# A change to a kernel

A Trainium2 kernel in raw Bass. Each change is traced through the code before it is run; then its result is given, and at the end why.

## The inputs

From the reference program:

~~~python
D_MODEL = 2048
BATCH = 1
SEQ = 256
DEPTH = 2
N_MIXERS = 2
N_ATTN_LAYERS = (DEPTH + 1) // 2
N_REC_LAYERS = DEPTH // 2
N_HEADS = 16
HEAD_DIM = D_MODEL // N_HEADS
MOBA_BLOCK = 256
MOBA_TOPK = 3
Q_CHUNK = 32
NUM_BUCKETS = 32
MAX_DISTANCE = 4096
D_RNN = D_MODEL
N_GATE_BLOCKS = 16
GATE_BLOCK = D_RNN // N_GATE_BLOCKS
CONV_WIDTH = 4
LRU_C = 8.0
D_FF = 4 * D_MODEL
EPS = 1e-6
kernel_name = "moba_rglru_interleaved_trunk"
_drawn_inputs = setup_inputs
def setup_inputs(seed: int = 0) -> dict:
    key = jax.random.key(seed)
    ks = jax.random.split(key, 20)
    f32 = jnp.float32
    nrm = lambda k, shape, s: jax.random.normal(k, shape, f32) * s
    u = jax.random.uniform(ks[13], (N_REC_LAYERS, D_RNN), f32, 0.9, 0.999)
    a0 = u ** (1.0 / LRU_C)
    lam = jnp.log(a0) - jnp.log1p(-a0)
    return {
        "x": nrm(ks[0], (BATCH, SEQ, D_MODEL), 1.0),
        "rel_bias": nrm(ks[1], (NUM_BUCKETS, N_HEADS), 0.5),
        "mix_norm": 1.0 + nrm(ks[2], (DEPTH, D_MODEL), 0.02),
        "mlp_norm": 1.0 + nrm(ks[3], (DEPTH, D_MODEL), 0.02),
        "final_norm": 1.0 + nrm(ks[4], (D_MODEL,), 0.02),
        "attn_w_qkv": nrm(ks[5], (N_ATTN_LAYERS, D_MODEL, 3 * N_HEADS * HEAD_DIM), D_MODEL ** -0.5),
        "attn_w_o": nrm(ks[6], (N_ATTN_LAYERS, N_HEADS * HEAD_DIM, D_MODEL), D_MODEL ** -0.5),
        "rec_w_in": nrm(ks[7], (N_REC_LAYERS, D_MODEL, 2 * D_RNN), D_MODEL ** -0.5),
        "rec_conv_w": nrm(ks[8], (N_REC_LAYERS, CONV_WIDTH, D_RNN), CONV_WIDTH ** -0.5),
        "rec_conv_b": nrm(ks[9], (N_REC_LAYERS, D_RNN), 0.01),
        "rec_w_rg": nrm(ks[10], (N_REC_LAYERS, N_GATE_BLOCKS, GATE_BLOCK, GATE_BLOCK), GATE_BLOCK ** -0.5),
        "rec_b_rg": nrm(ks[11], (N_REC_LAYERS, D_RNN), 0.01),
        "rec_w_ig": nrm(ks[12], (N_REC_LAYERS, N_GATE_BLOCKS, GATE_BLOCK, GATE_BLOCK), GATE_BLOCK ** -0.5),
        "rec_b_ig": nrm(ks[14], (N_REC_LAYERS, D_RNN), 0.01),
        "rec_lambda": lam,
        "rec_w_out": nrm(ks[15], (N_REC_LAYERS, D_RNN, D_MODEL), D_RNN ** -0.5),
        "mlp_w1": nrm(ks[16], (DEPTH, D_MODEL, D_FF), D_MODEL ** -0.5),
        "mlp_w2": nrm(ks[17], (DEPTH, D_FF, D_MODEL), D_FF ** -0.5),
    }
def setup_inputs(seed=0):
    import zlib
    import numpy as np
    out = dict(_drawn_inputs(seed))
    spreads = {}
    factors = {'mix_norm': 3.576,
     'final_norm': 23.732,
     'rec_conv_b': 19.404,
     'rec_b_rg': 169.377,
     'rec_b_ig': 31.142,
     'mlp_norm': 5.136}
    for name, (base, spread) in spreads.items():
        noise = np.random.default_rng([zlib.crc32(name.encode()), seed]).standard_normal(out[name].shape)
        drawn = base * np.exp(spread * noise) if base else spread * noise
        out[name] = __import__('jax').numpy.asarray(drawn.astype(out[name].dtype))
    for name, factor in factors.items():
        out[name] = (out[name] * factor).astype(out[name].dtype)
    return out
~~~

## The kernel

This version passes the check below. Parts that the changes do not touch are left out, as marked.

~~~python
import math
from contextlib import ExitStack
import numpy as np
import concourse.bass as bass
from concourse import mybir
P = 128
SEQ, D, HEADS, HD, DFF = 256, 2048, 16, 128, 8192
TT = SEQ // P
NB = 512
KT = D // P
UNITS = D // NB
PIECE_KT = 2
PPU = KT // PIECE_KT
CHUNK_KT = 4
CPU_ = KT // CHUNK_KT
RAW_SLOTS = 4
HL_SLOTS = 4
AHEAD = 3
QUARTERS = DFF // D
GH = NB // HD
CONV = 4
EPS = 1e-6
SCALE = HD ** -0.5
MASKED = -1e30
# ... lines 25 to 31 stand in the diff
    exact = BUCKETS // 2
    n = np.arange(SEQ)
    nf = np.maximum(n, exact).astype(np.float32)
    large = exact + (np.log(nf / np.float32(exact)) / np.float32(math.log(MAX_DISTANCE / exact))
# ... lines 36 to 39 left out
def count_uses():
    read, fulls = [0] * 8, [0] * 8
    uses = {}
    def part(keys, iterations=1):
        here, here_full = [0] * 8, [0] * 8
        for key, bank, accumulator in keys:
# ... lines 46 to 48 left out
        for key, bank, _ in keys:
# ... lines 50 to 54 left out
    def acc(key, bank):
# ... lines 56 to 75 left out
    def qkv(name, attn):
# ... lines 77 to 92 left out
PARTS = [("qkv0", 3, 1), ("qkv", 3, HEADS // GH - 1), ("o", UNITS, 1), ("mlp0", 2 * UNITS, QUARTERS),
         ("xr0", 1, 1), ("rec", 2, UNITS - 1), ("gate3", 1, 1), ("out", UNITS, 1),
         ("mlp1", 2 * UNITS, QUARTERS)]
PIECE0, PIECES = {}, 0
for _name, _units, _times in PARTS:
    PIECE0[_name] = PIECES
    PIECES += _units * _times * PPU
PER_LOOP = {name: units * PPU if times > 1 else 0 for name, units, times in PARTS}
SPLIT0 = {"x0": (0, 0), "attn": (8, 2), "attn3": (14, 0), "o": (16, 0), "mlp0": (24, 8), "x1": (56, 0),
          "": (64, 1), "3": (67, 0), "out": (68, 0), "mlp1": (76, 8)}
# ... lines 103 to 126 stand in the diff
    ALU, ACT, AX = mybir.AluOpType, mybir.ActivationFunctionType, mybir.AxisListType
    ctx = ExitStack()
    ctx.enter_context(nc.allow_non_contiguous_dma(reason="the small relative-bias table, once"))
    def sb(name, shape, dt=f32):
        return ctx.enter_context(nc.sbuf_tensor(name, shape, dt))
    def sem(name):
        return ctx.enter_context(nc.semaphore(name))
    xs = sb("xs", [P, TT, D])
    xT_hi, xT_lo = (sb(f"xT_{w}", [P, KT, SEQ], f32r) for w in ("hi", "lo"))
    hT_hi, hT_lo = (sb(f"hT_{w}", [P, KT, SEQ], f32r) for w in ("hi", "lo"))
# ... lines 137 to 141 left out
    vecs = sb("vecs", [P, NVEC, KT])
    gvec = sb("gvec", [P, NVEC - GV0, GH])
    poly = sb("poly", [P, 5, KT])
# ... lines 145 to 147 left out
    rstd = sb("rstd", [P, 5, TT])
    stat = sb("stat", [P, 3, GH, TT])
    eps = sb("eps", [P, 1])
    rbT = sb("rbT", [HEADS, BUCKETS])
    by_dist = sb("by_dist", [HEADS, 384])
    rows96 = sb("rows96", [96, 2, P])
# ... lines 154 to 161 left out
    PAD = CONV - 1
    xpad, xc = tile_of(0, GH, PAD + SEQ), tile_of(1040, GH, SEQ)
    t_r, t_i, e_a, root = (tile_of(2064 + 1024 * n, GH, SEQ) for n in range(4))
    g_t, g_2 = tile_of(6160, GH, SEQ), tile_of(7184, GH, SEQ)
    gate_w = tile_of(8208, 2 * GH, P)
    gain = tile_of(0, D)
    bank = [ctx.enter_context(nc.psum_tensor(f"bank{b}", [P, NB], f32)) for b in range(8)]
# ... lines 169 to 173 left out
    x_loaded = [sem(f"x_loaded{b}") for b in range(UNITS)]
    vecs_loaded = sem("vecs_loaded")
# ... lines 176 to 179 left out
    bias_loaded = sem("bias_loaded")
# ... lines 181 to 183 left out
    used = sem("used")
# ... lines 185 to 189 left out
    sums_ready = sem("sums_ready")
    ssum_ready = sem("ssum_ready")
    rms_ready = sem("rms_ready")
    rstd_ready = sem("rstd_ready")
    vecs_ready = sem("vecs_ready")
    expl_ready = sem("expl_ready")
    min_ready = sem("min_ready")
# ... lines 197 to 200 left out
    root_done = sem("root_done")
    g_poly_done = sem("g_poly_done")
    g_tanh_done = sem("g_tanh_done")
# ... lines 204 to 210 stand in the diff
    pool_order = sem("pool_order")
    def number(entry, i):
        return entry[0] + (entry[1] * i if entry[1] else 0)
    def of(key):
        return bank[USES[key][0]]
    def full(eng, key, i=0):
        b, _, _, n, step = USES[key]
        eng.wait_ge(bank_full[b], number((n + 1, step), i))
    def taken(eng, key, i=0):
        b, n, step, _, _ = USES[key]
        eng.wait_ge(bank_read[b], number((n + 1, step), i))
    def free(pe, key, i=0):
# ... lines 223 to 225 left out
    def piece_no(part, j, i, more=0):
        return number((PIECE0[part] + j + more, PER_LOOP[part]), i)
# ... lines 228 to 231 left out
    class Order:
# ... lines 233 to 241 left out
        def link(self, ins):
            self.n += 1
            ins.then_inc(self.done, 1)
            self.eng.wait_ge(self.done, number((self.base + self.n, self.step), self.i))
    block = ctx.enter_context(nc.Block())
    @block.sync
    def _(sp):
        def chunk(part, j, i, src):
            c = PIECE0[part] // 2 + j
# ... lines 251 to 270 stand in the diff
                    unit(part, u, i, mlp_w1[layer], i * D + u * NB)
                for u in range(UNITS):
                    unit(part, UNITS + u, i, mlp_w2[layer], u * NB, q=i)
        mlp_loads("mlp0", 0)
        unit("xr0", 0, 0, rec_w_in[0], 0)
        with sp.Fori(0, UNITS - 1) as i:
# ... lines 277 to 287 stand in the diff
    @block.gpsimd
    def _(pool):
        order = Order(pool, pool_order)
        order.link(pool.memset(ident[:, :], 0.0))
# ... lines 292 to 295 left out
        for b, first, end in bucket_runs():
            last = pool.tensor_copy(by_dist[:, SEQ - end:SEQ - first],
                                    rbT[:, b:b + 1].to_broadcast([HEADS, end - first]))
        last.then_inc(dist_ready, 1)
# ... lines 300 to 303 left out
        pool.dma_start(bias, bass.AP(dist_dram.tensor, P - 1, [[384 - 1, P], [384 * P, HEADS], [1, SEQ]]))\
            .then_inc(bias_loaded, 16)
# ... lines 306 to 315 left out
        pool.dma_start(gain, bass.AP(final_norm.tensor, 0, [[0, P], [1, D]])).then_inc(gain_loaded, 16)
    @block.scalar
    def _(act):
        order = Order(act, act_order)
        def split_hi(part, j, i):
            p = PIECE0[part] + j
            if part == "mlp1" and isinstance(i, int) and j >= PER_LOOP[part]:
                return
            c = p // 2
            if p % 2 == 0:
                act.wait_ge(raw_full[c % RAW_SLOTS],
                            number((16 * (c // RAW_SLOTS + 1), 2 * PER_LOOP[part]), i))
            if p >= HL_SLOTS:
                act.wait_ge(used, piece_no(part, j, i, 1 - HL_SLOTS))
            k = p % 2 * PIECE_KT
            act.activation(w_hi[:, p % HL_SLOTS, :, :], raw[:, c % RAW_SLOTS, k:k + PIECE_KT, :], ACT.Copy)\
               .then_inc(hi_split, 1)
        def evacuate(part, u, key, norm, i, to):
            act.wait_ge(used, piece_no(part, (u + 1) * PPU, i))
            act.wait_ge(rstd_ready, norm + 1)
            for t in range(TT):
                reads(act.activation(to[:, t, :], of((*key, t))[:, :], ACT.Copy,
                                     scale=rstd[:, norm, t:t + 1]), (*key, t))
        def hi_gained(key, r, vec, i=0):
            full(act, key, i)
            for kk in range(2):
                k = 2 * r + kk
                last = act.activation(xT_hi[:, k, :], of(key)[:, kk * SEQ:(kk + 1) * SEQ], ACT.Copy,
                                      scale=vecs[:, vec, k:k + 1])
            last.then_inc(hi_taken, 1)
        def sum_squares(norm, b):
            for t in range(TT):
                n = (norm * UNITS + b) * TT + t
                if n:
                    act.wait_ge(sums_ready, n)
                act.activation(junk[:, :], xs[:, t, b * NB:(b + 1) * NB], ACT.Square,
                               accum_out=sums[:, norm, t, b:b + 1]).then_inc(sums_ready, 1)
        def root_mean(norm):
# ... lines 354 to 376 stand in the diff
                if what == "E":
                    act.wait_ge(logits_ready, number((HEAD0[name][0] + h + 1, HEAD0[name][1]), i))
                    for t, (a, b) in enumerate(((0, P), (P, 384))):
                        last = act.activation(probs[:, h, a:b], probs[:, h, a:b], ACT.Exp,
                                              bias=stat[:, 0, h, t:t + 1], accum_out=stat[:, 1, h, t:t + 1])
                    last.then_inc(exp_done, 1)
                if what == "C":
                    full(act, (name, "PT", h), i)
                    reads(act.activation(probsT[:, h, :], of((name, "PT", h))[:, 0:384], ACT.Copy),
                          (name, "PT", h))
                if what == "A":
# ... lines 388 to 390 left out
                    act.activation(hT_hi[:, bass.ds(g * GH + 2 * h, 2), :],
                                   of(key)[:, :].rearrange("p (a b) -> p a b", a=2), ACT.Copy)\
                       .then_inc(hi_taken, 1)
# ... lines 394 to 400 stand in the diff
                if t == 2 * PPU - 1:
                    evacuate(part, 1, (part, "k"), 0, i, nat[:, 1, :, :])
                if t == 3 * PPU - 1:
                    evacuate(part, 2, (part, "v"), 0, i, V)
        qkv_part("qkv0", 0)
        with act.Fori(0, HEADS // GH - 1) as i:
            qkv_part("qkv", i)
        def after_block(name, u, norm, vec):
            for r in (2 * u, 2 * u + 1):
                hi_gained((name, "xT", r), r, vec)
            sum_squares(norm, u)
        def projection(name, norm, vec, steps):
# ... lines 413 to 420 stand in the diff
        def mlp_quarter(part, i, norm_after, final):
            for t in range(2 * UNITS * PPU):
                split_hi(part, t + AHEAD, i)
                u, k = divmod(t, PPU)
                if k == PPU - 1 and u < UNITS:
                    taken(act, (part, "w1", u, 1), i)
                    act.activation(nat[:, u % 2, :, :], nat[:, u % 2, :, :], ACT.Square).then_inc(squared, 1)
                if k == 2 and 1 <= u <= UNITS:
                    for r in range(2):
                        key = (part, "hT", u - 1, r)
                        full(act, key, i)
                        act.activation(hT_hi[:, 4 * (u - 1) + 2 * r:4 * (u - 1) + 2 * r + 2, :],
                                       of(key)[:, :].rearrange("p (a b) -> p a b", a=2), ACT.Copy)\
                           .then_inc(hi_taken, 1)
                if final and k == 1 and u > UNITS:
                    taken(act, (part, "w2", u - 1 - UNITS, 1), i)
                    sum_squares(norm_after, u - 1 - UNITS)
# ... lines 438 to 456 left out
        def rec_steps(steps, tail, i):
            for step in steps:
# ... lines 459 to 464 left out
                if step == "tanh_r":
                    for c in range(GH):
                        full(act, ("ri" + tail, c), i)
                        last = act.activation(t_r[:, c, :], of(("ri" + tail, c))[:, 0:SEQ], ACT.Tanh,
                                              scale=0.5, bias=gv(V_BR, c))
                    order.link(last)
                if step == "tanh_i":
                    for c in range(GH):
                        reads(act.activation(t_i[:, c, :], of(("ri" + tail, c))[:, SEQ:2 * SEQ], ACT.Tanh,
                                             scale=0.5, bias=gv(V_BI, c)), ("ri" + tail, c))
                if step == "exp":
                    for c in range(GH):
                        last = act.activation(e_a[:, c, :], t_r[:, c, :], ACT.Exp, scale=gv(V_L4, c),
                                              bias=gv(V_L4, c))
                    last.then_inc(exp_a_done, 1)
                if step == "tanh_a":
                    for c in range(GH):
                        last = act.activation(t_r[:, c, :], t_r[:, c, :], ACT.Tanh, scale=gv(V_L2, c),
                                              bias=gv(V_L2, c))
                    last.then_inc(tanh_a_done, 1)
                if step == "sqrt":
                    act.wait_ge(tanh_a_done, number((GROUP0[tail][0] + 1, GROUP0[tail][1]), i))
                    act.activation(root[:, :, :], t_r[:, :, :], ACT.Sqrt, scale=-1.0).then_inc(root_done, 1)
                if step == "gate":
                    part = "gate3" if tail else "rec"
                    evacuate(part, 0, ("gate" + tail,), 2, i, nat[:, 1, :, :])
                if step == "g_copy":
                    for r in range(2):
                        full(act, ("gT" + tail, r), i)
                        act.activation(g_t[:, 2 * r:2 * r + 2, :],
                                       of(("gT" + tail, r))[:, :].rearrange("p (a b) -> p a b", a=2), ACT.Copy)
                if step == "g_square":
# ... lines 497 to 503 stand in the diff
                if step == "y_hi":
                    act.wait_ge(y_ready, number((GROUP0[tail][0] + 1, GROUP0[tail][1]), i))
                    g = UNITS - 1 if tail else i
                    act.activation(hT_hi[:, bass.ds(g * GH, GH), :], g_t[:, :, :], ACT.Copy)\
                       .then_inc(hi_taken, 1)
        with act.Fori(0, UNITS - 1) as i:
            order.enter(REC_LINKS_ACT, i)
            for t in range(2 * PPU):
                split_hi("rec", t + AHEAD, i)
# ... lines 513 to 515 left out
            order.leave(UNITS - 1)
        for t in range(PPU):
            split_hi("gate3", t + AHEAD, 0)
# ... lines 519 to 527 stand in the diff
        def split_lo(part, j, i):
            p = PIECE0[part] + j
            if part == "mlp1" and isinstance(i, int) and j >= PER_LOOP[part]:
                return
            k = p % 2 * PIECE_KT
            dve.wait_ge(hi_split, piece_no(part, j, i, 1))
            dve.tensor_tensor(w_lo[:, p % HL_SLOTS, :, :], raw[:, p // 2 % RAW_SLOTS, k:k + PIECE_KT, :],
                              w_hi[:, p % HL_SLOTS, :, :].bitcast(f32), ALU.subtract).then_inc(lo_split, 1)
        def lo_gained(key, r, vec, split, i=0):
            dve.wait_ge(hi_taken, split + 1)
            for kk in range(2):
                k = 2 * r + kk
                last = dve.scalar_tensor_tensor(xT_lo[:, k, :], of(key)[:, kk * SEQ:(kk + 1) * SEQ],
                                                vecs[:, vec, k:k + 1], xT_hi[:, k, :].bitcast(f32),
                                                ALU.mult, ALU.subtract)
            reads(last, key)
# ... lines 544 to 546 left out
                                    hT_hi[:, k, :].bitcast(f32), ALU.subtract), key)
        def inverse_rms(norm):
            dve.wait_ge(sums_ready, TT * UNITS * (norm + 1))
# ... lines 550 to 557 stand in the diff
        dve.memset(eps[:, :], EPS)
        for n in range(2):
            full(dve, ("vecs", n))
            ins = dve.tensor_copy(vecs[:, 6 * n:6 * n + 6, :],
                                  of(("vecs", n))[:, 0:96].rearrange("p (a b) -> p a b", a=6))
            reads(ins, ("vecs", n))
# ... lines 564 to 591 stand in the diff
            for step in steps:
                what, h = step[0], int(step[1])
                parts = ((0, P), (P, 384))
                if what == "L":
                    key = (name, "S", h)
                    full(dve, key, i)
                    dve.scalar_tensor_tensor(probs[:, h, 0:P], of(key)[:, 0:P], SCALE,
                                             bias[:, g * GH + h, P:SEQ], ALU.mult, ALU.add)
                    ins = dve.scalar_tensor_tensor(probs[:, h, P:384], of(key)[:, P:384], SCALE,
                                                   bias[:, g * GH + h, :], ALU.mult, ALU.add)
                    reads(ins, key)
                    taken(dve, key, i)
                    for t, (a, b) in enumerate(parts):
                        last = dve.tensor_reduce(stat[:, 0, h, t:t + 1], probs[:, h, a:b], AX.X, ALU.max,
                                                 negate=True)
                    last.then_inc(logits_ready, 1)
                if what == "N":
                    dve.wait_ge(exp_done, number((HEAD0[name][0] + h + 1, HEAD0[name][1]), i))
                    order.link(dve.reciprocal(stat[:, 2, h, :], stat[:, 1, h, :]))
                    for t, (a, b) in enumerate(parts):
                        last = dve.tensor_scalar(probs[:, h, a:b], probs[:, h, a:b], stat[:, 2, h, t:t + 1],
                                                 None, ALU.mult)
                    last.then_inc(probs_ready, 1)
# ... lines 615 to 619 left out
                full(dve, (*key, r), i)
                reads(dve.tensor_copy(to[:, 2 * r:2 * r + 2, :],
                                      of((*key, r))[:, :].rearrange("p (a b) -> p a b", a=2)), (*key, r))
# ... lines 623 to 635 stand in the diff
            order.leave(HEADS // GH - 1)
        def projection(name, norm, vec, steps):
# ... lines 638 to 654 stand in the diff
                if k == 2 and 1 <= u <= UNITS:
                    for r in range(2):
                        n = 2 * (u - 1) + r
                        lo_plain((part, "hT", u - 1, r), slice(2 * n, 2 * n + 2),
                                 number((SPLIT0[part][0] + n + 1, SPLIT0[part][1]), i), i)
                if k == PPU - 1 and u < UNITS:
                    dve.wait_ge(used, piece_no(part, (u + 1) * PPU, i))
                    dve.wait_ge(rstd_ready, norm + 1)
                    for b in range(TT):
                        key = (part, "w1", u, b)
# ... lines 665 to 675 stand in the diff
        for r in range(4):
            lo_x1(r)
        for t in range(PPU):
            split_lo("xr0", t + AHEAD, 0)
# ... lines 680 to 682 left out
            if t == 2:
                dve.memset(xpad[:, :, 0:PAD], 0.0)
                inverse_rms(2)
        def gv(vec, c):
            return gvec[:, vec - GV0, c:c + 1]
        def rec_steps(steps, tail, i):
            g = UNITS - 1 if tail else i
            n = GROUP0[tail]
            for step in steps:
                if step == "conv0":
                    order.link(dve.tensor_copy(gvec[:, :, :], vecs[:, GV0:NVEC, bass.ds(g * GH, GH)]))
                    taken(dve, ("xrT" + tail, 1), i)
                    for c in range(GH):
                        last = dve.tensor_scalar(xc[:, c, :], xpad[:, c, PAD:], gv(V_W0 + PAD, c), gv(V_CB, c),
                                                 ALU.mult, ALU.add)
                    order.link(last)
                if step in ("conv1", "conv2", "conv3"):
                    j = PAD - int(step[4])
                    for c in range(GH):
                        last = dve.scalar_tensor_tensor(xc[:, c, :], xpad[:, c, j:j + SEQ], gv(V_W0 + j, c),
# ... lines 703 to 705 left out
                    else:
                        last.then_inc(conv_done, 1)
# ... lines 708 to 711 left out
                if step == "a":
                    dve.wait_ge(root_done, number((n[0] + 1, n[1]), i))
                    order.link(dve.scalar_tensor_tensor(t_r[:, :, :], e_a[:, :, :], 1.0, t_r[:, :, :],
                                                        ALU.add, ALU.mult))
                    order.link(dve.tensor_scalar(t_r[:, :, :], t_r[:, :, :], 1.0, None, ALU.add))
                if step == "b":
                    order.link(dve.scalar_tensor_tensor(e_a[:, :, :], e_a[:, :, :], 1.0, root[:, :, :],
                                                        ALU.add, ALU.mult))
                    order.link(dve.tensor_tensor(e_a[:, :, :], e_a[:, :, :], t_i[:, :, :], ALU.mult))
                if step == "scan":
                    for c in range(GH):
                        last = dve.tensor_tensor_scan(root[:, c, :], t_r[:, c, :], e_a[:, c, :], 0.0,
                                                      ALU.mult, ALU.add)
# ... lines 725 to 732 stand in the diff
                                                        ALU.add, ALU.mult))
                if step == "y":
                    dve.scalar_tensor_tensor(g_t[:, :, :], root[:, :, :], 0.25, g_t[:, :, :],
                                             ALU.mult, ALU.mult).then_inc(y_ready, 1)
                if step == "y_lo":
                    dve.wait_ge(hi_taken, number((SPLIT0[tail][0] + 1, SPLIT0[tail][1]), i))
                    dve.tensor_tensor(hT_lo[:, bass.ds(g * GH, GH), :], g_t[:, :, :],
                                      hT_hi[:, bass.ds(g * GH, GH), :].bitcast(f32), ALU.subtract)\
                       .then_inc(y_split, 1)
        with dve.Fori(0, UNITS - 1) as i:
            order.enter(REC_LINKS_DVE, i)
            for t in range(2 * PPU):
                split_lo("rec", t + AHEAD, i)
                rec_steps(REC_STEPS["dve"].get(t, []), "", i)
            order.leave(UNITS - 1)
        for t in range(PPU):
            split_lo("gate3", t + AHEAD, 0)
            rec_steps(REC_STEPS["dve"].get(t, []), "3", 0)
# ... lines 751 to 768 stand in the diff
            if before:
                before(k0)
            pe.wait_ge(lo_split, piece_no(part, j, i, 1))
            hi, lo = lhs
            for kk in range(PIECE_KT):
                k = k0 * PIECE_KT + kk
                wh, wl = w_hi[:, p % HL_SLOTS, kk, :], w_lo[:, p % HL_SLOTS, kk, :]
                for t in range(TT):
                    o, rows = of((*key, t))[:, :], slice(t * P, (t + 1) * P)
                    pe.matmul(o, hi[:, k, rows], wh, start=k == 0, stop=False)
                    pe.matmul(o, hi[:, k, rows], wl, start=False, stop=False)
                    last = pe.matmul(o, lo[:, k, rows], wh, start=False, stop=k == KT - 1)
            last.then_inc(used, 1)
        def x_block(key, r):
            free(pe, key)
            for kk in range(2):
                for t in range(TT):
                    k = 2 * r + kk
                    last = pe.transpose(of(key)[:, kk * SEQ + t * P:kk * SEQ + (t + 1) * P],
                                        xs[:, t, k * P:(k + 1) * P], ident[:, :])
            fills(last, key)
        def nat_block(key, slot, i):
            for r in range(2):
                free(pe, (*key, r), i)
                for kk in range(2):
                    for t in range(TT):
                        k = 2 * r + kk
                        last = pe.transpose(of((*key, r))[:, kk * SEQ + t * P:kk * SEQ + (t + 1) * P],
                                            nat[:, slot, t, k * P:(k + 1) * P], ident[:, :])
# ... lines 798 to 810 stand in the diff
                key = (name, {"S": "S", "T": "PT", "V": "PV"}[what], h)
                o = of(key)
                free(pe, key, i)
# ... lines 814 to 816 left out
                if what == "T":
                    pe.wait_ge(probs_ready, number((HEAD0[name][0] + h + 1, HEAD0[name][1]), i))
                    for n in range(3):
                        last = pe.transpose(o[:, n * P:(n + 1) * P], probs[:, h, n * P:(n + 1) * P], ident[:, :])
                    fills(last, key)
                if what == "V":
                    for n in range(2):
                        head = 2 * h + n
                        taken(pe, (name, "PT", head), i)
                        cols = slice(head * HD, (head + 1) * HD)
                        pe.matmul(o[:, n * SEQ:(n + 1) * SEQ], V[:, 0, cols], probsT[:, head, 0:SEQ],
                                  start=True, stop=False)
                        last = pe.matmul(o[:, n * SEQ + P:(n + 1) * SEQ], V[:, 1, cols],
                                         probsT[:, head, SEQ:384], start=False, stop=True)
                    fills(last, key)
        def qkv_part(part, i, before=None):
            for t in range(3 * PPU):
                u = t // PPU
# ... lines 835 to 840 stand in the diff
                if t == 2 * PPU + 2:
                    taken(pe, (part, "k", 1), i)
                    nat_block((part, "kT"), 1, i)
        qkv_part("qkv0", 0, lambda k: taken(pe, ("x0", k)))
        with pe.Fori(0, HEADS // GH - 1) as i:
# ... lines 846 to 857 stand in the diff
                x_block((name, "xT", r), r)
        def o_left(k):
            if k >= PPU - 2:
                taken(pe, ("attn3", "PV", k - (PPU - 2)))
            elif k == 0:
                taken(pe, ("attn", "PV", 1), HEADS // GH - 2)
                taken(pe, ("attn", "PV", 0), HEADS // GH - 2)
# ... lines 865 to 940 left out
~~~

## The check

Each version is built for the chip and then run in the instruction-level simulator with its race detector on. The run must end, and the outputs must be finite and agree with the reference within bounds. A version can fail by a data race, a semaphore race, a deadlock, NaN or inf, wrong values, a read of memory that it has not written, or a refusal by the build. The simulator fills memory that was never written with NaN and refuses most reads of bytes that still belong to an earlier tile. The race detector takes semaphore waits and drains, with what follows from them, as order. Queue order serves between TensorE's matmuls and transposes, except in the row-tile case below; on another engine it does not order a compute instruction's write after an earlier compute instruction's read, whatever the distance. It also counts as data races, when nothing orders them, two engines on one PSUM bank and 32-partition quadrant, reads included; two matmuls from different row tiles of one tiling mode into one bank and quadrant; and two Pool instructions in which different Q7 cores both read or both write the same 16 partitions, the cores being counted from each operand's start partition. A wait on an engine's compute instruction covers its earlier compute instructions. Most reads of SBUF or PSUM bytes last written under another tensor's name are refused, padding included.

## Change 1, to the kernel above

~~~diff
--- before.py
+++ after.py
@@ -25,7 +25,7 @@
 BUCKETS, MAX_DISTANCE = 32, 4096
 GELU_C = math.sqrt(2.0 / math.pi)
 GELU_K = 0.044715
-(V_MIX0, V_MLP0, V_MIX1, V_MLP1, V_CB, V_BR, V_BI, V_LAM, V_W0) = range(9)
+(V_MIX0, V_MIX1, V_MLP0, V_MLP1, V_CB, V_BR, V_BI, V_LAM, V_W0) = range(9)
 V_L2, V_L4, NVEC = 12, 13, 14
 GV0 = V_CB
 def bucket_runs():
@@ -103,24 +103,28 @@
 SQUARED0 = {"mlp0": (0, 4), "mlp1": (16, 4)}
 HEAD0 = {"attn": (0, 4), "attn3": (12, 0)}
 GROUP0 = {"": (0, 1), "3": (3, 0)}
-REC_LINKS_DVE, REC_LINKS_ACT = 12, 1
+REC_LINKS_DVE, REC_LINKS_ACT = 11, 1
 LOOP_STEPS = {
     "pe": {0: ["S0", "S1"], 2: ["S2", "S3"], 8: ["T0", "T1"], 9: ["T2", "T3"], 11: ["V0"], 12: ["V1"]},
     "act": {2: ["E0"], 3: ["E1"], 4: ["E2"], 5: ["E3"], 9: ["C0", "C1"], 10: ["C2", "C3"], 12: ["A0"], 13: ["A1"]},
     "dve": {1: ["L0"], 2: ["L1"], 3: ["L2"], 4: ["L3"], 5: ["N0", "N1"], 6: ["N2", "N3"], 12: ["A0"], 13: ["A1"]},
 }
 TAIL_STEPS = {
-    "pe": {-1: ["S0", "S1"], 0: ["S2", "S3"], 2: ["T0", "T1"], 3: ["T2", "T3"], 4: ["V0"], 5: ["V1"]},
-    "act": {0: ["E0"], 1: ["E1", "E2"], 2: ["E3", "C0", "C1"], 3: ["C2", "C3"], 4: ["A0"], 5: ["A1"]},
-    "dve": {0: ["L0", "L1", "L2"], 1: ["L3", "N0", "N1"], 2: ["N2", "N3"], 4: ["A0"], 5: ["A1"]},
+    "pe": {-1: ["S0", "S1"], 0: ["S2", "S3"], 4: ["T0", "T1"], 6: ["T2", "T3"], 7: ["V0"], 8: ["V1"]},
+    "act": {1: ["E0"], 2: ["E1"], 3: ["E2"], 4: ["E3"], 5: ["C0", "C1"], 7: ["C2", "C3"], 8: ["A0"], 9: ["A1"]},
+    "dve": {0: ["L0"], 1: ["L1"], 2: ["L2"], 3: ["L3", "N0"], 4: ["N1"], 5: ["N2", "N3"], 8: ["A0"], 9: ["A1"]},
 }
 REC_STEPS = {
-    "pe": {1: ["xrT"], 5: ["ri"], 10: ["gT"]},
-    "act": {1: ["pad"], 5: ["tanh_r"], 6: ["tanh_i"], 7: ["gate", "exp"], 8: ["tanh_a"], 9: ["sqrt"],
-            10: ["g_copy"], 11: ["g_square"], 12: ["g_tanh"], 13: ["y_hi"]},
-    "dve": {2: ["conv0"], 3: ["conv1"], 4: ["conv2"], 5: ["conv3"], 8: ["u"], 9: ["a"], 10: ["b"],
-            11: ["g_poly", "scan"], 12: ["gelu"], 13: ["y", "y_lo"]},
+    "pe": {0: ["xrT"], 5: ["ri"], 9: ["gT"]},
+    "act": {0: ["pad"], 5: ["tanh_r"], 6: ["tanh_i"], 7: ["exp"], 8: ["gate", "tanh_a"], 9: ["sqrt"],
+            10: ["g_copy"], 11: ["g_square"], 13: ["g_tanh"], 15: ["y_hi"]},
+    "dve": {1: ["conv0"], 2: ["conv1"], 3: ["conv2"], 4: ["conv3"], 8: ["u"], 10: ["a"], 11: ["b"],
+            12: ["g_poly", "scan"], 14: ["gelu", "y"], 15: ["y_lo"]},
 }
+SPAN = PPU - 2
+PROJECTION = [(u, k) for u in (0, 1) for k in range(SPAN)] + [(u, k) for u in (0, 1) for k in range(SPAN, PPU)] + \
+    [(u, k) for u in range(2, UNITS) for k in range(PPU)]
+DONE = [PROJECTION.index((u, PPU - 1)) for u in range(UNITS)]
 def trunk(nc, x, rel_bias, mix_norm, mlp_norm, final_norm, attn_w_qkv, attn_w_o, rec_w_in, rec_conv_w,
           rec_conv_b, rec_w_rg, rec_b_rg, rec_w_ig, rec_b_ig, rec_lambda, rec_w_out, mlp_w1, mlp_w2, out):
     f32, f32r, bf16 = mybir.dt.float32, mybir.dt.float32r, mybir.dt.bfloat16
@@ -204,7 +208,8 @@
     y_ready = sem("y_ready")
     y_split = sem("y_split")
     gain_loaded = sem("gain_loaded")
-    y_out = sem("y_out")
+    y_out = [sem(f"y_out{b}") for b in range(UNITS)]
+    gained = sem("gained")
     stored = sem("stored")
     act_order = sem("act_order")
     dve_order = sem("dve_order")
@@ -251,20 +256,28 @@
             if c >= RAW_SLOTS:
                 sp.wait_ge(lo_split, piece_no(part, 2 * j, i, 2 - 2 * RAW_SLOTS))
             sp.dma_start(raw[:, c % RAW_SLOTS, :, :], src).then_inc(raw_full[c % RAW_SLOTS], 16)
-        def unit(part, u, i, w, col, q=None):
+        def unit(part, u, i, w, col, q=None, between=None):
             w = w.rearrange("(q c k p) n -> q c p k n", c=CPU_, k=CHUNK_KT, p=P)
             for c in range(CPU_):
                 chunk(part, u * CPU_ + c, i, w[0 if q is None else q, c, :, :, bass.ds(col, NB)])
-        for b in range(UNITS):
+                if between:
+                    between(c)
+        def load_x(b):
             sp.dma_start(xs[:, :, b * NB:(b + 1) * NB], x_rows[:, :, b * NB:(b + 1) * NB])\
               .then_inc(x_loaded[b], 16)
+        def projection_loads(part, w):
+            for t in range(0, UNITS * PPU, 2):
+                u, k = PROJECTION[t]
+                chunk(part, t // 2, 0, w.rearrange("(c k p) n -> c p k n", k=CHUNK_KT, p=P)
+                      [k // 2, :, :, u * NB:(u + 1) * NB])
+        load_x(0)
+        load_x(1)
         for n in range(3):
-            unit("qkv0", n, 0, attn_w_qkv[0], n * D)
+            unit("qkv0", n, 0, attn_w_qkv[0], n * D, between=(lambda c: c < 2 and load_x(2 + c)) if n == 0 else None)
         with sp.Fori(0, HEADS // GH - 1) as i:
             for n in range(3):
                 unit("qkv", n, i, attn_w_qkv[0], i * NB + (n * D + NB))
-        for u in range(UNITS):
-            unit("o", u, 0, attn_w_o[0], u * NB)
+        projection_loads("o", attn_w_o[0])
         def mlp_loads(part, layer):
             with sp.Fori(0, QUARTERS) as i:
                 for u in range(UNITS):
@@ -277,11 +290,10 @@
             unit("rec", 0, i, rec_w_in[0], i * NB + D)
             unit("rec", 1, i, rec_w_in[0], i * NB + NB)
         unit("gate3", 0, 0, rec_w_in[0], D + (UNITS - 1) * NB)
-        for u in range(UNITS):
-            unit("out", u, 0, rec_w_out[0], u * NB)
+        projection_loads("out", rec_w_out[0])
         mlp_loads("mlp1", 1)
-        for b in range(UNITS):
-            sp.wait_ge(y_out, b + 1)
+        for b in (3, 0, 2, 1):
+            sp.wait_ge(y_out[b], 1)
             sp.dma_start(out_rows[:, :, b * NB:(b + 1) * NB], xs[:, :, b * NB:(b + 1) * NB])\
               .then_inc(stored, 16)
         sp.wait_ge(stored, 16 * UNITS)
@@ -354,23 +366,30 @@
             act.wait_ge(ssum_ready, norm + 1)
             act.activation(rms[:, norm, :], ssum[:, norm, :], ACT.Sqrt, scale=1.0 / D, bias=eps[:, :])\
                .then_inc(rms_ready, 1)
-        rows = [mix_norm[0], mlp_norm[0], mix_norm[1], mlp_norm[1], rec_conv_b[0], rec_b_rg[0],
-                rec_b_ig[0], rec_lambda[0]] + [rec_conv_w[0, j] for j in range(CONV)]
-        for n, v in enumerate(rows):
-            act.dma_start(rows96[n % 6 * KT:(n % 6 + 1) * KT, n // 6, :], v.rearrange("(c p) -> c p", p=P))\
+        act.dma_start(rows96[0:32, 0, :], mix_norm.rearrange("l (c p) -> (l c) p", p=P)).then_inc(vecs_loaded, 16)
+        act.dma_start(rows96[32:64, 0, :], mlp_norm.rearrange("l (c p) -> (l c) p", p=P)).then_inc(vecs_loaded, 16)
+        for n, v in ((4, rec_conv_b), (5, rec_b_rg), (6, rec_b_ig), (7, rec_lambda)):
+            act.dma_start(rows96[n % 6 * KT:(n % 6 + 1) * KT, n // 6, :], v[0].rearrange("(c p) -> c p", p=P))\
                .then_inc(vecs_loaded, 16)
+        act.dma_start(rows96[32:96, 1, :], rec_conv_w[0].rearrange("j (c p) -> (j c) p", p=P))\
+           .then_inc(vecs_loaded, 16)
         act.dma_start(rbT[:, :], rel_bias.rearrange("b h -> h b")).then_inc(rb_loaded, 16)
         act.wait_ge(vecs_ready, 1)
-        for r in range(KT // 2):
+        for r in range(4):
             hi_gained(("x0", r), r, V_MIX0)
-        for j in range(AHEAD):
-            split_hi("qkv0", j, 0)
-        for b in range(UNITS):
-            act.wait_ge(x_loaded[b], 16)
-            sum_squares(0, b)
-        root_mean(0)
-        act.wait_ge(min_ready, 1)
-        act.activation(poly[:, 1, :], poly[:, 0, :], ACT.Exp).then_inc(expl_ready, 1)
+            if r < AHEAD:
+                split_hi("qkv0", r, 0)
+        def start_steps(t):
+            if t < 2:
+                for r in (4 + 2 * t, 5 + 2 * t):
+                    hi_gained(("x0", r), r, V_MIX0)
+            if 2 <= t < 2 + UNITS:
+                act.wait_ge(x_loaded[t - 2], 16)
+                sum_squares(0, t - 2)
+            if t == 6:
+                root_mean(0)
+                act.wait_ge(min_ready, 1)
+                act.activation(poly[:, 1, :], poly[:, 0, :], ACT.Exp).then_inc(expl_ready, 1)
         def attention_steps(steps, name, i):
             for step in steps:
                 what, h = step[0], int(step[1])
@@ -394,7 +413,9 @@
         def qkv_part(part, i):
             for t in range(3 * PPU):
                 split_hi(part, t + AHEAD, i)
-                if part == "qkv":
+                if part == "qkv0":
+                    start_steps(t)
+                else:
                     attention_steps(LOOP_STEPS["act"].get(t, []), "attn", i)
                 if t == PPU - 1:
                     evacuate(part, 0, (part, "q"), 0, i, nat[:, 0, :, :])
@@ -413,8 +434,8 @@
             for t in range(UNITS * PPU):
                 split_hi(name, t + AHEAD, 0)
                 steps(t)
-                if t % PPU == 2 and t > PPU:
-                    after_block(name, t // PPU - 1, norm, vec)
+                if t - 3 in DONE:
+                    after_block(name, DONE.index(t - 3), norm, vec)
             after_block(name, UNITS - 1, norm, vec)
             root_mean(norm)
         projection("o", 1, V_MLP0, lambda t: attention_steps(TAIL_STEPS["act"].get(t, []), "attn3", 0))
@@ -497,7 +518,7 @@
                     for r in range(2):
                         reads(act.activation(g_2[:, 2 * r:2 * r + 2, :],
                                              of(("gT" + tail, r))[:, :].rearrange("p (a b) -> p a b", a=2),
-                                             ACT.Square), ("gT" + tail, r))
+                                             ACT.Square, scale=math.sqrt(GELU_K)), ("gT" + tail, r))
                 if step == "g_tanh":
                     act.wait_ge(g_poly_done, number((GROUP0[tail][0] + 1, GROUP0[tail][1]), i))
                     act.activation(g_2[:, :, :], g_2[:, :, :], ACT.Tanh, scale=GELU_C).then_inc(g_tanh_done, 1)
@@ -519,9 +540,17 @@
             rec_steps(REC_STEPS["act"].get(t, []), "3", 0)
         projection("out", 3, V_MLP1, lambda t: rec_steps(REC_STEPS["act"].get(t + PPU, []), "3", 0))
         mlp("mlp1", 4)
+        act.activation(poly[:, 0, 0:1], eps[:, :], ACT.Sqrt)
         taken(act, ("mlp1", "w2", UNITS - 1, 1), QUARTERS - 1)
         sum_squares(4, UNITS - 1)
         root_mean(4)
+        act.wait_ge(rstd_ready, 5)
+        act.wait_ge(gained, UNITS - 1)
+        for b in (0, 1):
+            for t in range(TT):
+                last = act.activation(xs[:, t, b * NB:(b + 1) * NB], xs[:, t, b * NB:(b + 1) * NB], ACT.Copy,
+                                      scale=rstd[:, 4, t:t + 1])
+            last.then_inc(y_out[b], 1)
     @block.vector
     def _(dve):
         order = Order(dve, dve_order)
@@ -550,8 +579,8 @@
             dve.reduce_sum(ssum[:, norm, :], sums[:, norm, :, :], AX.X).then_inc(ssum_ready, 1)
             dve.wait_ge(rms_ready, norm + 1)
             dve.reciprocal(rstd[:, norm, :], rms[:, norm, :]).then_inc(rstd_ready, 1)
-        def add_to_x(part, u, key, b, i):
-            dve.wait_ge(used, piece_no(part, (u + 1) * PPU, i))
+        def add_to_x(part, pieces, key, b, i):
+            dve.wait_ge(used, piece_no(part, pieces, i))
             for t in range(TT):
                 reads(dve.tensor_tensor(xs[:, t, b * NB:(b + 1) * NB], of((*key, t))[:, :],
                                         xs[:, t, b * NB:(b + 1) * NB], ALU.add), (*key, t))
@@ -564,28 +593,36 @@
         taken(dve, ("vecs", 1))
         dve.tensor_scalar(vecs[:, V_BR:V_BI + 1, :], vecs[:, V_BR:V_BI + 1, :], 0.5, None, ALU.mult)\
            .then_inc(vecs_ready, 1)
-        for r in range(KT // 2):
+        def lo_x0(r):
             lo_gained(("x0", r), r, V_MIX0, SPLIT0["x0"][0] + r)
-        for j in range(AHEAD):
-            split_lo("qkv0", j, 0)
-        inverse_rms(0)
+        for r in range(4):
+            lo_x0(r)
+            if r < AHEAD:
+                split_lo("qkv0", r, 0)
         lam, low, e, z, z2, p = vecs[:, V_LAM, :], poly[:, 0, :], poly[:, 1, :], poly[:, 2, :], \
             poly[:, 3, :], poly[:, 4, :]
-        order.link(dve.tensor_scalar(z, lam, -1.0, None, ALU.mult))
-        dve.tensor_tensor(low, lam, z, ALU.min).then_inc(min_ready, 1)
-        dve.wait_ge(expl_ready, 1)
-        order.link(dve.tensor_scalar(z, e, 2.0, None, ALU.add))
-        order.link(dve.reciprocal(p, z))
-        order.link(dve.tensor_tensor(z, e, p, ALU.mult))
-        order.link(dve.tensor_tensor(z2, z, z, ALU.mult))
-        order.link(dve.tensor_scalar(p, z2, 1.0 / 17, None, ALU.mult))
-        for n in range(7, 0, -1):
-            order.link(dve.scalar_tensor_tensor(p, p, 1.0 / (2 * n + 1), z2, ALU.add, ALU.mult))
-        order.link(dve.scalar_tensor_tensor(p, p, 1.0, z, ALU.add, ALU.mult))
-        order.link(dve.tensor_scalar(low, lam, 0.0, 2.0, ALU.min, ALU.mult))
-        order.link(dve.scalar_tensor_tensor(vecs[:, V_L2, :], p, -4.0, low, ALU.mult, ALU.add))
-        order.link(dve.tensor_scalar(vecs[:, V_L4, :], vecs[:, V_L2, :], 2.0, None, ALU.mult))
-        dve.wait_ge(bias_loaded, 16)
+        def start_steps(t):
+            if t < 2:
+                lo_x0(4 + 2 * t)
+                lo_x0(5 + 2 * t)
+            if t == 4:
+                order.link(dve.tensor_scalar(z, lam, -1.0, None, ALU.mult))
+                dve.tensor_tensor(low, lam, z, ALU.min).then_inc(min_ready, 1)
+            if t == 6:
+                inverse_rms(0)
+            if t == PPU:
+                dve.wait_ge(expl_ready, 1)
+                order.link(dve.tensor_scalar(z, e, 2.0, None, ALU.add))
+                order.link(dve.reciprocal(p, z))
+                order.link(dve.tensor_tensor(z, e, p, ALU.mult))
+                order.link(dve.tensor_tensor(z2, z, z, ALU.mult))
+                order.link(dve.tensor_scalar(p, z2, 1.0 / 17, None, ALU.mult))
+                for n in range(7, 0, -1):
+                    order.link(dve.scalar_tensor_tensor(p, p, 1.0 / (2 * n + 1), z2, ALU.add, ALU.mult))
+                order.link(dve.scalar_tensor_tensor(p, p, 1.0, z, ALU.add, ALU.mult))
+                order.link(dve.tensor_scalar(low, lam, 0.0, 2.0, ALU.min, ALU.mult))
+                order.link(dve.scalar_tensor_tensor(vecs[:, V_L2, :], p, -4.0, low, ALU.mult, ALU.add))
+                order.link(dve.tensor_scalar(vecs[:, V_L4, :], vecs[:, V_L2, :], 2.0, None, ALU.mult))
         def attention_steps(steps, name, i):
             split = SPLIT0[name]
             g = i if name == "attn" else HEADS // GH - 1
@@ -623,13 +660,16 @@
         def qkv_part(part, i):
             for t in range(3 * PPU):
                 split_lo(part, t + AHEAD, i)
-                if part == "qkv":
+                if part == "qkv0":
+                    start_steps(t)
+                else:
                     attention_steps(LOOP_STEPS["dve"].get(t, []), "attn", i)
                 if t == 2 * PPU - 2:
                     copy_heads((part, "qT"), qT, i)
                 if t == 2 * PPU + 3:
                     copy_heads((part, "kT"), kT, i)
         qkv_part("qkv0", 0)
+        dve.wait_ge(bias_loaded, 16)
         with dve.Fori(0, HEADS // GH - 1) as i:
             order.enter(GH, i)
             qkv_part("qkv", i)
@@ -638,17 +678,18 @@
             for t in range(UNITS * PPU):
                 split_lo(name, t + AHEAD, 0)
                 steps(t)
-                u, k = divmod(t, PPU)
-                if k == 2 and u:
-                    for r in (2 * u - 2, 2 * u - 1):
+                if t - 3 in DONE:
+                    u = DONE.index(t - 3)
+                    for r in (2 * u, 2 * u + 1):
                         lo_gained((name, "xT", r), r, vec, SPLIT0[name][0] + r)
-                if k == PPU - 1:
-                    add_to_x(name, u, (name, "acc", u), u, 0)
+                if t in DONE:
+                    u = DONE.index(t)
+                    add_to_x(name, t + 1, (name, "acc", u), u, 0)
             for r in (KT // 2 - 2, KT // 2 - 1):
                 lo_gained((name, "xT", r), r, vec, SPLIT0[name][0] + r)
             inverse_rms(norm)
         projection("o", 1, V_MLP0, lambda t: attention_steps(TAIL_STEPS["dve"].get(t, []), "attn3", 0))
-        def mlp_quarter(part, norm, i):
+        def mlp_quarter(part, norm, i, final=False):
             for t in range(2 * UNITS * PPU):
                 split_lo(part, t + AHEAD, i)
                 u, k = divmod(t, PPU)
@@ -665,11 +706,19 @@
                         reads(dve.tensor_scalar(nat[:, u % 2, b, :], of(key)[:, :], rstd[:, norm, b:b + 1],
                                                 0.0, ALU.mult, ALU.max), key)
                 if k == PPU - 1 and u >= UNITS:
-                    add_to_x(part, u, (part, "w2", u - UNITS), u - UNITS, i)
+                    add_to_x(part, t + 1, (part, "w2", u - UNITS), u - UNITS, i)
+                if final and k == 3 and u > UNITS:
+                    b = u - 1 - UNITS
+                    dve.wait_ge(gain_loaded, 16)
+                    dve.wait_ge(sums_ready, (4 * UNITS + b + 1) * TT)
+                    for n in range(TT):
+                        last = dve.tensor_tensor(xs[:, n, b * NB:(b + 1) * NB], xs[:, n, b * NB:(b + 1) * NB],
+                                                 gain[:, b * NB:(b + 1) * NB], ALU.mult)
+                    last.then_inc(gained, 1)
         def mlp(part, norm):
             with dve.Fori(0, QUARTERS - 1) as i:
                 mlp_quarter(part, norm, i)
-            mlp_quarter(part, norm, QUARTERS - 1)
+            mlp_quarter(part, norm, QUARTERS - 1, part == "mlp1")
         mlp("mlp0", 1)
         def lo_x1(r):
             lo_gained(("x1", r), r, V_MIX1, SPLIT0["x1"][0] + r)
@@ -725,8 +774,8 @@
                     order.link(last)
                 if step == "g_poly":
                     taken(dve, ("gT" + tail, 1), i)
-                    order.link(dve.tensor_scalar(g_2[:, :, :], g_2[:, :, :], GELU_K, 1.0, ALU.mult, ALU.add))
-                    dve.tensor_tensor(g_2[:, :, :], g_2[:, :, :], g_t[:, :, :], ALU.mult).then_inc(g_poly_done, 1)
+                    dve.scalar_tensor_tensor(g_2[:, :, :], g_2[:, :, :], 1.0, g_t[:, :, :], ALU.add, ALU.mult)\
+                       .then_inc(g_poly_done, 1)
                 if step == "gelu":
                     dve.wait_ge(g_tanh_done, number((n[0] + 1, n[1]), i))
                     order.link(dve.scalar_tensor_tensor(g_t[:, :, :], g_2[:, :, :], 1.0, g_t[:, :, :],
@@ -751,18 +800,21 @@
         projection("out", 3, V_MLP1, lambda t: rec_steps(REC_STEPS["dve"].get(t + PPU, []), "3", 0))
         mlp("mlp1", 3)
         inverse_rms(4)
-        dve.wait_ge(gain_loaded, 16)
         dve.wait_ge(rstd_ready, 5)
-        for b in range(UNITS):
-            cols = slice(b * NB, (b + 1) * NB)
-            for t in range(TT):
-                last = dve.scalar_tensor_tensor(xs[:, t, cols], xs[:, t, cols], rstd[:, 4, t:t + 1],
-                                                gain[:, cols], ALU.mult, ALU.mult)
-            last.then_inc(y_out, 1)
+        b = UNITS - 1
+        for t in range(TT):
+            last = dve.scalar_tensor_tensor(xs[:, t, b * NB:], xs[:, t, b * NB:], rstd[:, 4, t:t + 1],
+                                            gain[:, b * NB:], ALU.mult, ALU.mult)
+        last.then_inc(y_out[b], 1)
+        dve.wait_ge(gained, UNITS - 1)
+        for t in range(TT):
+            last = dve.tensor_scalar(xs[:, t, 2 * NB:3 * NB], xs[:, t, 2 * NB:3 * NB], rstd[:, 4, t:t + 1],
+                                     None, ALU.mult)
+        last.then_inc(y_out[2], 1)
     @block.tensor
     def _(pe):
-        def piece(part, j, i, key, lhs, before=None):
-            p, k0 = PIECE0[part] + j, j % PPU
+        def piece(part, j, i, key, lhs, before=None, k0=None):
+            p, k0 = PIECE0[part] + j, j % PPU if k0 is None else k0
             if k0 == 0:
                 for t in range(TT):
                     free(pe, (*key, t), i)
@@ -798,13 +850,14 @@
                 fills(last, (*key, r))
         xT, hT = (xT_hi, xT_lo), (hT_hi, hT_lo)
         pe.wait_ge(ident_ready, 1)
-        pe.wait_ge(vecs_loaded, 16 * 12)
+        pe.wait_ge(vecs_loaded, 16 * 7)
         for n in range(2):
             fills(pe.transpose(of(("vecs", n))[:, 0:96], rows96[:, n, :], ident[0:96, 0:96]), ("vecs", n))
-        for r in range(KT // 2):
-            if r % 2 == 0:
-                pe.wait_ge(x_loaded[r // 2], 16)
-            x_block(("x0", r), r)
+        def x0_blocks(first, end):
+            for r in range(first, end):
+                pe.wait_ge(x_loaded[r * 2 * P // NB], 16)
+                x_block(("x0", r), r)
+        x0_blocks(0, 4)
         def attention_steps(steps, name, i):
             for step in steps:
                 what, h = step[0], int(step[1])
@@ -835,6 +888,8 @@
                 piece(part, t, i, (part, "qkv"[u]), xT, before if u == 0 else None)
                 if part == "qkv":
                     attention_steps(LOOP_STEPS["pe"].get(t, []), "attn", i)
+                elif t < 2:
+                    x0_blocks(4 + 2 * t, 6 + 2 * t)
                 if t == 2 * PPU - 3:
                     taken(pe, (part, "q", 1), i)
                     nat_block((part, "qT"), 0, i)
@@ -846,12 +901,13 @@
             qkv_part("qkv", i)
         def projection(name, steps, before):
             for t in range(UNITS * PPU):
-                u, k = divmod(t, PPU)
-                piece(name, t, 0, (name, "acc", u), hT, before if u == 0 else None)
+                u, k = PROJECTION[t]
+                piece(name, t, 0, (name, "acc", u), hT, before if u == 0 else None, k)
                 steps(t)
-                if k == 1 and u:
-                    taken(pe, (name, "acc", u - 1, 1))
-                    for r in (2 * u - 2, 2 * u - 1):
+                if t - 2 in DONE:
+                    u = DONE.index(t - 2)
+                    taken(pe, (name, "acc", u, 1))
+                    for r in (2 * u, 2 * u + 1):
                         x_block((name, "xT", r), r)
             taken(pe, (name, "acc", UNITS - 1, 1))
             for r in (KT // 2 - 2, KT // 2 - 1):
~~~

### Trace

1. The hunks in order:
 - Vector indices: V_MIX1 and V_MLP0 swap.
 - REC_LINKS_DVE 12 to 11; TAIL_STEPS and REC_STEPS are retimed; PROJECTION and DONE are new.
 - Semaphores: `y_out` becomes four, `gained` is added.
 - Sync: x blocks 2 and 3 load between weight chunks; projection chunks are reordered; stores go out as 3, 0, 2, 1.
 - Scalar: seven vector loads instead of twelve; x0 work moves into qkv0; the Square takes a scale; a dummy Sqrt and a final scaling of xs blocks 0 and 1 are added.
 - Vector: x0 and poly work moves into qkv0; projection, `g_poly`, early gain multiply and final scaling change.
 - Tensor: wait 16*7, x0 blocks 4 to 7 inside qkv0, reordered projection pieces.

2. Small vectors. Do rows match indices? `rows96[0:32, 0, :]` takes mix_norm layers 0 and 1, indices 0 and 1. Rows 32:64 are mlp_norm, indices 2 and 3. Entries 4 and 5 land at 64:80 and 80:96; 6 and 7 at slot 1 rows 0:16 and 16:32; conv weights fill 32:96, indices 8 to 11. All 192 rows are written. The loads number 2+4+1 = 7, and the wait is 112. This agrees.

3. Start of qkv0. Scalar does hi_gained 0..3 interleaved with split_hi 0..2; Vector mirrors that. Tensor does blocks 0..3, then piece 0, then blocks 4 and 5, then piece 1, then 6 and 7. Can the three wait in a ring? Piece 0 needs x0 0 taken and lo_split 1; both come before any engine reaches block 4. Scalar at t=0 does split_hi(3), p=3 so no `used` wait, then hi_gained(4), fed by Tensor after piece 0. At t=1 split_hi(4) needs used 1. Piece k waits for x0 k through `before`, and block k is always issued by then. hi_taken rises in r order, matching `SPLIT0["x0"][0] + r`. No ring.
 Bank numbers of x0 and of the q accumulator are in left-out lines. Blocks 4 to 7 now come after q's opening; whether a count depends on that order cannot be read.

4. x blocks 2 and 3: `between` fires after chunks 0 and 1, which have c < RAW_SLOTS and do not wait. Blocks 4..7 wait `x_loaded[r * 2 * P // NB]`, indices 2,2,3,3. This closes.

5. Statistics. Squares run at Scalar t=2..5; Vector t=6 inverse_rms waits sums_ready 8; Scalar root_mean at t=6 follows its split_hi(9), so Vector's split_lo(9) can proceed. Exp waits min_ready from Vector t=4; Vector waits expl_ready at t=8. Rewriting `z` and `low` at t=8 comes after Exp, which came after `min`. The q evacuation at t=7 finds rstd_ready 1. The bias wait moved to before the loop that first reads bias.

6. Projection order. PROJECTION is (0,0..5), (1,0..5), (0,6),(0,7),(1,6),(1,7), then units 2 and 3; DONE = [13, 15, 23, 31]. Chunks take even t: (0,0),(0,2),(0,4),(1,0)...(0,6),(1,6); each pair shares a chunk of four K tiles, and `k // 2` selects 0..3. `piece` gets k0 explicitly, so start falls at k0=0 and stop at k0=7. Weights and hT rows match.
 Vector adds block 0 at t=13 with `used` for 14 pieces, and block 1 at t=15 for 16. Tensor transposes block 0 at t=15, block 1 at t=17, block 2 at t=25, and the last after the loop; the gained copies come at t=16, 18, 26. Unit 2 opens at t=16. Could accumulators 0 and 1 share banks? The old order already wrote unit 1 while unit 0 was being read at its end, and `free` guards a reuse; the numbers themselves are left out.

7. Attention tail. Tensor t=4 T1 needs N1 at Vector t=4, which needs E1 at Scalar t=2. N3 at Vector t=5 needs E3 at Scalar t=4, whose split_hi(7) needs only four used pieces. T2 at Tensor t=6 follows N2; C2 and C3 at Scalar t=7 need used 7, reached before T2. V1 at t=8 needs C3. A1 is at t=9, while the first k=6 piece is t=12 with its `taken(attn3 PV)`. Sequence S, T, V is unchanged. Unit 1 now opens at t=6, before T2, T3, V0 and V1; in the loop T and V likewise run with the k accumulator open and in the old tail with unit 0 open, which points to separate banks without proving them.

8. Recurrent steps. Shown links: conv0 2, a 2, b 2, scan 1, gelu 1. The rest, conv1, conv2 and u, are in lines partly left out; the old total was 12, including one in g_poly. Exactly one link is removed, so 11 agrees.
 New g_poly: Square with scale sqrt(GELU_K) gives K·g²; plus 1, times g_t is the old polynomial. Vector waits taken gT, which covers g_copy and Square. The lost link ordered only the old two-step polynomial; scan's inputs are linked by b. `gelu` overwrites g_t after g_tanh_done, which covers g_poly. `y` follows gelu's link, and root is linked by scan.

9. Retimed rings. xrT at t=0 waits the previous xr evacuation, which needs no further Tensor piece of the new trip. pad is at Scalar t=0, conv0 at Vector t=1. gate at Scalar t=8 needs used 8, and gT at Tensor t=9. g_poly 12, g_tanh 13, gelu and y 14, y_hi 15, y_lo 15. split_lo leads each Vector step, so Tensor gets pieces up to t+3. In the tail, t=15 is "out" t=7, before the first k=6 at t=12. hi_taken 68 precedes out's xT copies. Does tanh_a overwrite t_r too near exp's read? Both keep t=7 and t=8 in the same order, and the added evacuation between them removes no wait; no change there.

10. Early gain. At u=5,6,7, k=3 Vector waits sums_ready 34, 36, 38, which Scalar gives at k=1 after `taken(w2, b, 1)`. That covers the squares' reads and Vector's own add. Later adds touch other columns. gain_loaded is waited first; the pool's wait before that load is left out.

11. End. The dummy Sqrt writes `poly[:, 0, 0:1]`, last read by Vector before waits that Scalar has passed; eps is long written. Scalar waits rstd_ready 5 and gained 3, then scales blocks 0 and 1. Vector does block 3 with rstd and gain, then waits gained 3 and scales block 2. Each block gets gain once and rstd once, after all squares, since rstd needs them. Every y_out[b] gets one increment, and Sync waits each before its store. Copy with a per-partition scale in SBUF is legal on ScalarE; the Trainium skill gives func(scale·in + bias).

12. No fault is found in printed lines. The riskiest new access is the in-place gain multiply of xs, closed by `dve.wait_ge(sums_ready, (4 * UNITS + b + 1) * TT)` and, for its readers, by the `gained` waits. The residue is bank numbering around x0 and unit 1 in the left-out table. The forecast is a pass.

Verdict before the run: it passes the check (chance of passing: 84 in 100).

### Result

The version passed the check.

## Why change 1 passed

A near version deadlocked:

~~~text
DeadlockException: Deadlock detected!
simulate(): machine quiescent with 56 timeline(s) still parked — deadlock:
  core 0 I-1019: parked on SemWait { wait: SyncWait { sync_type: semaphore, id: 139, ant_name: Some("ssum_ready"), wait_mode: sem_ge_imm, wait_value: Some(1), wait_reg: None }, receive_overhead_ns: 8 }
  core 0 I-2990: parked on SemWait { wait: SyncWait { sync_type: semaphore, id: 130, ant_name: Some("hi_split"), wait_mode: sem_ge_imm, wait_value: Some(10), wait_reg: None }, receive_overhead_ns: 7 }
[cut]
~~~

From that version to this one:

~~~diff
--- before.py
+++ after.py
@@ -387,7 +387,6 @@
                 act.wait_ge(x_loaded[t - 2], 16)
                 sum_squares(0, t - 2)
-            if t == 5:
+            if t == 6:
                 root_mean(0)
-            if t == 6:
                 act.wait_ge(min_ready, 1)
                 act.activation(poly[:, 1, :], poly[:, 0, :], ACT.Exp).then_inc(expl_ready, 1)
~~~

The easiest place to break was the new `start_steps` inside qkv0, where Scalar and Vector now trade statistics while weight pieces flow.

On Scalar, trip t first runs `split_hi(part, t + AHEAD, i)`, with AHEAD 3. On Vector, trip 6 first runs `split_lo`, which for piece 9 waits `hi_split` at 10, and only then `inverse_rms(0)`, which raises `ssum_ready`. `root_mean(0)` waits `ssum_ready` 1. So Scalar must have issued its tenth split before that wait. With `if t == 6:` it has: pieces 0 to 9 are split. `split_hi` for piece 9 needs only `used` 6, which does not depend on the statistics.

The near version called `root_mean(0)` under `if t == 5:`. Scalar had then issued nine splits, pieces 0 to 8. The message shows exactly those two waits: `ssum_ready` 1 at I-1019, likely Scalar's Sqrt, and `hi_split` 10 at I-2990, likely Vector's subtract for piece 9. Each waits for what stands behind the other.

The rule comes from the code: each engine meets its waits in program order. The message confirms it.

On a chip. No chip run of this version is shown, and a pass in the simulator leaves that open.

The trace in hindsight. The forecast was right. Step 5 decided it: it put `root_mean` at t=6 after `split_hi(9)`, "so Vector's split_lo(9) can proceed", which is the ring that the near version closed. 

Step 12 ranked the in-place gain multiply as riskiest; the near run points instead to the order in step 5.

Steps 3 and 6 left bank numbers open, step 7 inferred separate banks from the old schedule, and step 8 took three links from left-out lines by subtraction. Step 9 named no wait ordering `tanh_a`'s write of `t_r` after `exp`'s read. The pass settles these for the checker only.

To carry over. When per-trip work on two engines is moved into a loop that runs a pipelined prefetch, write out for the exact trip how many prefetch increments each engine has issued before each cross-engine wait, and check that neither waits for something queued behind the other's wait.
